# A change to a kernel

A Trainium2 kernel in raw Bass. Each change is traced through the code before it is run; then its result is given, and at the end why.

## The inputs

From the reference program:

~~~python
D_MODEL = 1024
BATCH = 1
SEQ = 512
DEPTH = 1
DEC_BATCH = 8
DEC_SEQ = 8
PAST_LEN = 4096
PAGE_SIZE = 128
N_META = 16
D_LRU = 1024
LRU_BLOCKS = 16
LRU_BW = D_LRU // LRU_BLOCKS
LRU_CONV = 4
LRU_C = 8.0
ML_HEADS = 4
D_ML = 1024
ML_DH = D_ML // ML_HEADS
MLSTM_CHUNK = 64
D_FF = 2816
FFN_CONV = 3
N_IN = D_LRU + 4 * D_ML + 2 * ML_HEADS + 2 * D_MODEL
EPS = 1e-6
kernel_name = "hawk_mlstm_parallel_gated_convffn_step"
~~~

The reference program's inputs, by name, type and shape:

~~~text
x_prompt: float32 [1, 512, 1024]
x_sample: float32 [8, 8, 1024]
state_lru_conv: float32 [1, 8, 3, 1024]
state_lru_h: float32 [1, 8, 1024]
state_mlstm_C: float32 [1, 8, 4, 256, 256]
state_mlstm_n: float32 [1, 8, 4, 256]
state_mlstm_m: float32 [1, 8, 4]
state_ffn_conv: float32 [1, 8, 2, 5632]
meta_tokens: float32 [16, 1024]
norm1_g: float32 [1, 1024]
w_in: float32 [1, 1024, 7176]
b_in: float32 [1, 7176]
lru_conv_w: float32 [1, 4, 1024]
lru_conv_b: float32 [1, 1024]
lru_w_r: float32 [1, 16, 64, 64]
lru_b_r: float32 [1, 1024]
lru_w_i: float32 [1, 16, 64, 64]
lru_b_i: float32 [1, 1024]
lru_lambda: float32 [1, 1024]
mlstm_head_g: float32 [1, 1024]
w_branch_a: float32 [1, 1024, 1024]
w_branch_b: float32 [1, 1024, 1024]
w_out: float32 [1, 1024, 1024]
norm2_g: float32 [1, 1024]
w_up: float32 [1, 1024, 5632]
ffn_conv_w: float32 [1, 3, 5632]
ffn_conv_b: float32 [1, 5632]
w_down: float32 [1, 2816, 1024]
final_g: float32 [1024]
~~~

## The kernel

This version passes the check below. Parts that the changes do not touch are left out, as marked.

~~~python
import numpy as np
import concourse.bass as bass
from concourse import mybir
from contextlib import ExitStack
F32 = mybir.dt.float32
F32R = mybir.dt.float32r
ALU = mybir.AluOpType
ACT = mybir.ActivationFunctionType
AX = mybir.AxisListType
ds = bass.ds
D = 1024
P = 128
KT = D // P
SEQ, META = 512, 16
TP = SEQ + META
NB, LS = 8, 8
T = TP + NB * LS
M0 = META - 2
HALF = M0 + 2 * P
BEGIN = 512 - HALF
HALF_D = T // 2
TD = T - META
TT = -(-T // P)
LAST = T - (TT - 1) * P
# ... lines 25 to 30 left out
HK = FF // P // 2
# ... lines 32 to 40 left out
COL_GA = COL_F + HEADS
COL_GB = COL_GA + D
C_N1, C_N2, C_BIN, C_BGA, C_BGB, C_CW, C_CB, C_BR, C_BI = 0, 8, 16, 56, 64, 72, 104, 112, 120
C_LAM, C_HG, C_H0 = 128, 136, 144
C_NS, C_FCB, C_FG = 256, 320, 364
# ... lines 46 to 48 left out
NROW = 15
COL_GROUPS = ((0, 8), (8, NROW))
ROWS = [128, 80, 116, 88, 44, 96, 96] + [88] * 8
B_GATE, B_U, B_GA, B_HEAD0, B_WA = 0, 1, 9, 17, 25
# ... lines 53 to 57 left out
B_HALF = 2 * HK + 8
B_END = B_FFN + 2 * B_HALF
T_COLS = 0
T_XN = 1
XN = 16
T_COLS2 = T_XN + XN
# ... lines 64 to 69 stand in the diff
    f, part = n % 8, n // 8
    return (f, 0, SPLIT) if part == 0 else (f, SPLIT, T)
PARTS = (1, 2, 0, 3)
TILES, T_NEXT = {}, T_HEAD0
for h_ in range(-1, HEADS):
    names = [("proj", h_ + 1, n_) for n_ in range(8)]
    for name_ in names:
        TILES[name_] = T_NEXT
        T_NEXT += 1
# ... lines 79 to 88 stand in the diff
UGR = LW - 1 + LS
UW = US + UGR * NB
# ... lines 91 to 98 left out
TW = TT * P
PAIR = 2 * LS
# ... lines 101 to 113 left out
TB = 4 * T
SLOT = 4 * HK * P
WS = P + 16
# ... lines 117 to 122 left out
CV_N = SEQ + UG * NB
# ... lines 124 to 139 left out
        self.eng, self.sem, self.base, self.n = eng, sem, 0, 0
# ... lines 141 to 146 left out
    def link(self, ins):
        self(ins)
        self.wait()
# ... lines 150 to 164 left out
def flat(ap):
    return ap.rearrange("p o t -> p (o t)")
def hybrid_layer(nc, a, o):
    w_in, b_in = a["w_in"][0], a["b_in"][0]
    ctx = ExitStack()
    with ctx:
        base = 16512
        def sb(name, shape, off, dt=F32):
            return nc.alloc_sbuf_tensor_at(name, shape, dt, offset=base + off)
        def sem(name):
            return ctx.enter_context(nc.semaphore(name))
        o_a = 6 * SLOT
        o_c = o_a + 16 * TB + LINE
# ... lines 178 to 183 stand in the diff
        def shifted(name, off):
# ... lines 185 to 190 left out
        xh, xl = x_split[:, 0:8], x_split[:, 8:16]
# ... lines 192 to 207 stand in the diff
        k = head_slot("k", [P, 2, TW], 2 * TB)
        so = head_slot("sig_o", [P, 2, T], 2 * TB + 8 * TW)
# ... lines 210 to 255 left out
        xsq = sb("x_sq", [P, 2, T], o_c)
# ... lines 257 to 265 left out
        pr = sb("product", [P, TD], o_c + 3 * TB + 8 * D)
        whi3 = sb("whi_third", [P, HK * P], o_p - 2 * SLOT - 64, F32R)
# ... lines 268 to 275 stand in the diff
        def gate_rows_of(ap, j):
            return bass.AP(ap.tensor, ap.offset + 32 * j, [ap.ap[0], [HEADS, 2], [1, HEADS]])
        def spaced(w):
            return w[:, 0:KT * WS].rearrange("p (k m) -> p k m", m=WS)[:, :, 0:P]
        def packed(ap):
            return ap.rearrange("p (k m) -> p k m", m=P)
# ... lines 282 to 289 left out
        cols = sb("cols", [P, NROW * P], o_p)
        r = o_p + 512 * NROW
        ident = sb("ident", [P, P], r)
        ones = sb("ones", [P, P], r + 512)
# ... lines 294 to 300 left out
        misc = sb("misc", [P, 256], r + 288)
        cp = [cp0, sb("c_prompt1", [P, 2, VW], r + 1312)]
        ss, rms, eps, one = misc[:, 0:5], misc[:, 8:13], misc[:, 16:17], misc[:, 17:18]
# ... lines 304 to 309 stand in the diff
        gT = misc[:, 208:208 + 4 * TT]
        guard = misc[:, 228:228 + 4 * TT]
        nss, ng, rtok = misc[:, 144:149], misc[:, 152:157], misc[:, 160:165]
        wsum = misc[:, 168:170]
# ... lines 314 to 319 stand in the diff
        ring = ctx.enter_context(nc.psum_tensor("ring", [P, 2, 2, 512], F32))
        bank = ctx.enter_context(nc.psum_tensor("bank", [P, 4, 512], F32))
        wide = [ring[:, s].rearrange("p h t -> p (h t)") for s in range(2)]
# ... lines 323 to 330 left out
        def bank2(s):
            return bank[:, 2 * s:2 * s + 2].rearrange("p h t -> p (h t)")
        def of(z, t0=0, t1=T):
            return z[:, BEGIN + t0:BEGIN + t1]
        def of_down(z, t0, t1=T):
            return z[:, 512 - HALF_D + t0:512 - HALF_D + t1]
        def of_first(z, t0=0, t1=T):
# ... lines 338 to 343 stand in the diff
            s = ffn_bank(n)
            return wide[(T_FFN + s) % 2] if s < 2 else bank2(s - 2)
# ... lines 346 to 349 left out
        w_loaded = [sem("w_loaded0"), sem("w_loaded1")]
        w_hi, w_lo = sem("w_hi"), sem("w_lo")
        tile_done, tile_evicted = sem("tile_done"), sem("tile_evicted")
        x_in = [sem(f"x_in{i}") for i in range(TT)]
# ... lines 354 to 365 stand in the diff
        bd_in, negc_ready = sem("bd_in"), sem("negc_ready")
# ... lines 367 to 404 left out
        act_step, dve_step, pool_step = sem("act_step"), sem("dve_step"), sem("pool_step")
# ... lines 406 to 411 left out
        def _(sp):
            def kview(w, kt_):
                return w.rearrange("(k p) m -> p k m", p=P)
            def load(b, slot, src, c0, k0=0, kn=KT):
                sp.dma_start(stage[:, slot, 0:kn * P].rearrange("p (k m) -> p k m", m=P),
                             src.rearrange("(k p) m -> p k m", p=P)[:, k0:k0 + kn, c0]
                             ).then_inc(w_loaded[slot], 16)
# ... lines 419 to 427 left out
            def load_tile(dst, sems, i):
                if i == 0:
                    sp.dma_start(dst[0:META, 0], meta).then_inc(sems[0], 16)
                    sp.dma_start(dst[META:P, 0], xp[0:P - META]).then_inc(sems[0], 16)
                elif i < TT - 1:
                    sp.dma_start(dst[:, i], xp[P * i - META:P * i - META + P]).then_inc(sems[i], 16)
# ... lines 434 to 448 stand in the diff
                wr, wi = (a[n][0].rearrange("(p two) c d -> two c p d", two=2)[hf] for n in ("lru_w_r", "lru_w_i"))
# ... lines 450 to 455 stand in the diff
                    (2, 64, aview(a["ffn_conv_b"][0])), (2, 108, aview(a["final_g"])),
# ... lines 457 to 459 left out
                    (6, 0, a["state_lru_conv"][0, 4:8].rearrange("b j (f c) -> (b j f) c", c=P))))
# ... lines 461 to 473 stand in the diff
                return D * (1 + part) + DH * h + P * j
            def main_load(g):
                b = B_U + g
                sp.wait_ge(w_lo, b - 1)
                if g < 16:
                    c0 = P * g if g < 8 else COL_GA + P * (g - 8)
                    load(b, b % 2, w_in, slice(c0, c0 + P))
                elif g < 24:
                    c0 = head_col(g - 16)
# ... lines 483 to 485 left out
            def swap_halves(p):
                sp.wait_ge(conv_done, p + 1)
                if p >= 3:
                    sp.wait_ge(lru_ps, p - 1)
# ... lines 490 to 496 stand in the diff
                        swap_halves(p)
# ... lines 498 to 622 left out
            for j in (2, 3):
                sp.wait_ge(w_lo, B_WB + j - 1)
# ... lines 625 to 627 left out
            for n in range(C_SLOTS):
# ... lines 629 to 635 stand in the diff
                    sp.wait_ge(w_lo, b - 1)
                    load(b, (B_WB + j) % 2, wb, ds(256 * i + 128 * j, P))
# ... lines 638 to 688 left out
        def _(pool):
# ... lines 690 to 706 left out
            for b in range(NB):
                c0 = 2 * PAIR * (b // 2) + PAIR + LS * (b % 2)
# ... lines 709 to 717 left out
            def lo(b, slot, n):
                pool.wait_ge(w_hi, b)
                pool.tensor_tensor(spaced(wlo[:, slot]), packed(stage[:, slot, 0:n]), spaced(whi[:, slot]).bitcast(F32),
                                   ALU.subtract).then_inc(w_lo, 1)
            def los(b0, n, size):
# ... lines 723 to 750 stand in the diff
            st(pool.memset(vt[1][:, :, DH:VW], 1.0))
            st(pool.memset(q[0][:, :, 0:M0], 0.0))
# ... lines 753 to 756 left out
            pool.wait_ge(w_lo, B_WB + 2)
# ... lines 758 to 768 left out
        def _(act):
            st = Chain(act, act_step)
            def hi(b, slot, n, t, loaded):
                act.wait_ge(w_loaded[slot], loaded)
                if t is not None:
                    act.wait_ge(tile_done, t)
                act.activation(spaced(whi[:, slot]), packed(stage[:, slot, 0:n]), ACT.Copy).then_inc(w_hi, 1)
            def loads_of(b):
                return 16 * ((b + 1) // 2)
# ... lines 778 to 786 left out
            for r0, src in ((8, aview(a["norm2_g"][0])), (16, aview(b_in[0:5 * D])),
                            (56, aview(b_in[COL_GA:COL_GA + 2 * D]))):
                act.dma_start(rows[r0:r0 + src.shape[0], 0], src).then_inc(rows_in[0], 16)
            act.wait_ge(const_done, 1)
            st(act.activation(misc[:, 207:208], eps, ACT.Sqrt))
            for r0, src in ((72, a["lru_conv_w"][0].rearrange("j (f c) -> (j f) c", c=P)),
                            (104, aview(a["lru_conv_b"][0])), (112, aview(a["lru_b_r"][0])),
                            (120, aview(a["lru_b_i"][0]))):
                act.dma_start(rows[r0:r0 + src.shape[0], 0], src).then_inc(rows_in[0], 16)
            def square_tile(i):
                n = P if i < TT - 1 else LAST
# ... lines 798 to 804 stand in the diff
                if i % 2:
# ... lines 806 to 823 stand in the diff
                    ins = act.activation(cols[:, P * m:P * m + ROWS[m]],
                                         wide[t % 2][:, P * (m - m0):P * (m - m0) + ROWS[m]], ACT.Copy)
                    if m < m1 - 1:
                        st(ins)
                    else:
                        ins.then_inc(tile_evicted, 1)
            square_tile(0)
# ... lines 831 to 872 stand in the diff
                if p:
# ... lines 874 to 895 left out
            def lru_period(g):
                for p in range(8):
                    if LRU_EXP[p] == g:
                        lru_decay(p)
                if g == LRU_EXP[7]:
                    act.wait_ge(gate_abs, 1)
                    act.activation(gs[:, 2, :], gs[:, 2, :], ACT.Exp, scale=-1.0).then_inc(gate_exp, 1)
                for p in range(8):
                    if LRU_ROOT[p] == g:
                        lru_root(p)
                for p in range(8):
                    if LRU_TURN[p] == g:
                        lru_sigmoids(p)
                for p in range(8):
                    if LRU_SPLIT[p] == g:
# ... lines 911 to 917 stand in the diff
                act.wait_ge(tile_evicted, t)
                act.activation(u[:, g, US:UW].rearrange("p (b l) -> p b l", l=UGR)[:, :, LW - 1:],
                               of(z, TP).rearrange("p (b l) -> p b l", l=LS), ACT.Identity, bias=bias
                               ).then_inc(tile_evicted, 1)
            def main_hi(g):
                b = B_U + g + 2
                hi(b, b % 2, D, main_tile(g) + 1, loads_of(b))
# ... lines 925 to 927 left out
            def project(n):
                h, part, j = n // 8, PARTS[n % 8 // 2], n % 2
# ... lines 930 to 954 left out
            def spread(h):
# ... lines 956 to 958 left out
                for c in range(TT):
                    wc = wt[s][:, P * c:P * c + P]
                    act.activation(wc, wc, ACT.Exp, bias=gT[:, 4 * c + h:4 * c + h + 1]).then_inc(w_done, 1)
                act.wait_ge(eg_in[s], 16 * (h // 2 + 1))
                act.activation(ebcs[s][:, :], ebcs[s][:, :], ACT.Exp).then_inc(e_done, 1)
            def gate_evict():
                act.wait_ge(gate_rows_in, 48)
                act.wait_ge(gate_summed, 1)
# ... lines 967 to 978 stand in the diff
                elif g < 16:
                    f = g - 8
                    if f == 0:
                        act.wait_ge(x_spill, 16)
# ... lines 983 to 1139 left out
        def _(dve):
            st = Chain(dve, dve_step)
            stt, ts, tt, cpy = dve.scalar_tensor_tensor, dve.tensor_scalar, dve.tensor_tensor, dve.tensor_copy
            def mul_add(out, in0, scalar, in1, op0=ALU.mult, op1=ALU.add):
                return stt(out=out, in0=in0, scalar=scalar, in1=in1, op0=op0, op1=op1)
            def square_tile(i, count):
                n = P if i < TT - 1 else LAST
                dve.wait_ge(x_in[i], 16 if i < TT - 1 else 32)
# ... lines 1148 to 1204 stand in the diff
                st.link(dve.reciprocal(z2, z))
# ... lines 1206 to 1215 left out
            dve.wait_ge(tile_evicted, T_COLS2 + 1)
            st(ts(qb, cols[:, C_BIN + 8:C_BIN + 16], 1.0 / 16, None, ALU.mult))
            for g in range(2):
                hist = cols[:, C_LC[g]:C_LC[g] + 96].rearrange("p (b l f) -> p f b l", l=LW - 1, f=8)
                for b in range(4):
                    q0 = US + UGR * (4 * g + b)
                    st(cpy(u[:, :, q0:q0 + LW - 1], hist[:, :, b, :]))
# ... lines 1223 to 1231 stand in the diff
                st.link(ts(lam[4], L_, -1.0, 0.0, ALU.mult, ALU.max))
                st.link(tt(lam[4], lam[4], lam[1], ALU.add))
                ts(negc, lam[4], -LRU_C, None, ALU.mult).then_inc(negc_ready, 1)
                st(cpy(nst[:, 1:NS, :], cols[:, C_NS:C_NS + 64].rearrange("p (b n) -> p b n", n=8)))
            def conv(f):
                dve.wait_ge(tile_evicted, T_U + 1 + f)
# ... lines 1238 to 1317 left out
            def gates_inter():
                A, M = yy, s4
# ... lines 1320 to 1328 left out
                dve.memset(misc[:, 202:203], 0.0).then_inc(gates_ready, 1)
# ... lines 1330 to 1332 left out
            def evict_wa(f):
                t = T_WA + f
                dve.wait_ge(tile_done, t + 1)
                dve.wait_ge(tile_evicted, t)
# ... lines 1337 to 1342 stand in the diff
            dve.memset(vf[:, :, N0 + 4 * PAIR:N0 + 5 * PAIR], 0.0).then_inc(pad_zero, 1)
            for g in range(3, 24):
# ... lines 1345 to 1544 left out
            tt(spaced(wlo[:, b % 2]), packed(stage[:, b % 2, 0:D]), spaced(whi[:, b % 2]).bitcast(F32), ALU.subtract).then_inc(w_lo, 1)
            def wb_pair(i):
                for j in range(2):
                    f, t = 2 * i + j, T_WB + 2 * i + j
                    g_, m_ = gbs[:, ds(f, 1), M0:], merged[:, ds(f, 1), M0:]
                    dve.wait_ge(tile_done, t + 1)
                    dve.wait_ge(tile_evicted, t)
                    tt(flat(g_), of(wide[(T_WB + j) % 2], M0), flat(g_), ALU.mult).then_inc(tile_evicted, 1)
                    dve.wait_ge(tile_evicted, t + 1)
                    tt(flat(m_), flat(m_), flat(g_), ALU.add).then_inc(m_done, 1)
# ... lines 1555 to 1567 stand in the diff
                    r_ = resid[:, ds(f, 1), M0:]
                    dve.wait_ge(tile_done, t + 1)
                    tt(flat(r_), of(wide[(T_OUT + j) % 2], M0), flat(r_), ALU.add).then_inc(tile_evicted, 1)
                    dve.wait_ge(x2_hi, f + 1)
                    mul_add(flat(xl[:, ds(f, 1), M0:]), flat(r_), cols[:, ds(f + C_N2, 1)],
                            flat(xh[:, ds(f, 1), M0:]).bitcast(F32), ALU.mult, ALU.subtract).then_inc(x2_lo, 1)
# ... lines 1574 to 1677 left out
        def _(pe):
            def begin(t):
                if not isinstance(t, int) or t >= 2:
                    pe.wait_ge(tile_evicted, t - 1)
            def split_product(z, slot, kn, xh_, xl_, wait_k=None, ks=None, weight=None, m0=0):
                wh, wl = weight or (whi[:, slot], wlo[:, slot])
                for kk in ks or range(kn):
                    if wait_k:
                        wait_k(kk)
                    for m, (w, x) in enumerate(((wh, xh_), (wh, xl_), (wl, xh_))):
                        for t0, t1 in halves(m0):
                            x_ = x[:, kk, t0:t1] if t0 else early(x, kk, t1)
# ... lines 1690 to 1701 stand in the diff
            pe.transpose(ring_bank(3)[:, 0:8], rows[0:8, 0, :], ident[0:8, 0:8]).then_inc(tile_done, 1)
            def keep_clock(count):
                for _ in range(count):
                    pe.transpose(bank[:, 0, 0:P], ident[:, :], ident[:, :])
            keep_clock(10)
            def row_transposes(t, m0, m1):
                for m in range(m0, m1):
# ... lines 1709 to 1733 stand in the diff
                        last = pe.matmul(bank[32 * j:32 * j + 32, 2 + hf, 0:T // 2], gate_w[:, kk, :],
                                         x_raw[:, kk, T // 2 * hf:T // 2 * hf + T // 2], start=kk < 4, stop=kk >= 4,
                                         tile_position=(0, 32 * j), skip_group_check=True)
# ... lines 1737 to 1808 stand in the diff
                        for hf in range(2):
# ... lines 1810 to 1814 left out
                A, B = slice(0, BW), slice(BW, P)
                for hf in range(2):
                    c_ = slice(UH * hf, UH * hf + UH)
                    for g, k_, m_ in ((0, A, A), (0, B, B), (1, A, B), (1, B, A)):
                        x_ = us[p % 2][k_, c_] if g else uc[k_, p, c_]
# ... lines 1820 to 1832 stand in the diff
                    pe.wait_ge(w_lo, b + 1)
# ... lines 1834 to 1837 left out
                m0 = 0 if h < HEADS and PARTS[n // 2] in (1, 2) else M0
                last = split_product(wide[proj_slot(h, n)], b % 2, KT, xh, xl, ks=ks, m0=m0)
                if ks[-1] == KT - 1:
                    last.then_inc(tile_done, 1)
# ... lines 1842 to 2101 left out
~~~

## The check

Each version is built for the chip and then run in the instruction-level simulator with its race detector on. The run must end, and the outputs must be finite and agree with the reference within bounds. A version can fail by a data race, a semaphore race, a deadlock, NaN or inf, wrong values, a read of memory that it has not written, or a refusal by the build. The simulator fills memory that was never written with NaN and refuses most reads of bytes that still belong to an earlier tile.

## Change 1, to the kernel above

~~~diff
--- before.py
+++ after.py
@@ -64,6 +64,7 @@
 T_U = T_COLS2 + 2
 T_GA = T_U + 8
 T_HEAD0 = T_GA + 8
+RAW = 2
 SPLIT = 2 * P
 GATE_W = 32 + HEADS
 def job(n):
@@ -79,10 +80,10 @@
     if h_ < 0:
         T_WA = T_NEXT
         T_NEXT += 8
-LRU_TURN = (3, 6, 9, 11, 13, 15, 17, 19)
-LRU_EXP = (4, 7, 10, 12, 14, 16, 18, 20)
-LRU_ROOT = (5, 8, 12, 14, 16, 18, 21, 21)
-LRU_SPLIT = (6, 9, 13, 15, 17, 19, 22, 23)
+LRU_TURN = (4, 6, 9, 11, 13, 15, 17, 19)
+LRU_EXP = (5, 7, 10, 12, 14, 16, 18, 20)
+LRU_ROOT = (6, 8, 12, 14, 16, 18, 21, 21)
+LRU_SPLIT = (7, 9, 13, 15, 17, 19, 22, 23)
 LRU_SWAP = (0, 6, 7, 9, 12, 14, 16, 18)
 U0 = LW - 1
 US = U0 + TP
@@ -178,6 +179,7 @@
         o_b = o_c + 8 * TB
         o_h = o_b + 8 * TB
         o_p = o_h + 85568
+        SB_HEAD = 6 * TB + 10272 + 384
         stage = sb("stage", [P, 2, HK * P], 0)
         whi = sb("whi", [P, 2, HK * P], 2 * SLOT, F32R)
         wlo = sb("wlo", [P, 2, HK * P], 4 * SLOT, F32R)
@@ -192,16 +194,16 @@
         merged = sb("merged", [P, 8, T], o_c)
         hb = sb("hb", [P, 8, T], o_b)
         gs = sb("gate_scratch", [HEADS, 6, T], o_b)
-        sq_tok = [sb(f"sq_tok{j}", [P, D], o_b + 4 * D * j) for j in range(2)]
+        x_scaled = [sb(f"x_scaled{i}", [P, D], o_b + 4 * D * i if i < TT - 1 else o_h + SB_HEAD) for i in range(TT)]
         resid = sb("resid", [P, 8, T], o_b)
         x_raw = sb("x_raw", [P, 8, T], o_c)
-        diag = [sb(f"rms_diag{i}", [P, P], o_b + 8 * D + 512 * i) for i in range(TT)]
-        xn_full = [sb(f"xn_full{i}", [P, T - SPLIT], o_b + 8 * D + 512 * TT + 4 * (T - SPLIT) * i) for i in range(6)]
-        assert 8 * D + 512 * TT + 24 * (T - SPLIT) <= 8 * TB
+        assert 4 * D * (TT - 1) <= 7 * TB
         x_tok = sb("x_tok", [P, TT, D], o_h)
-        rrow = sb("rms_row", [P, T], o_h + 4 * D * TT)
-        SB = 6 * TB + 10272 + 384
-        assert 4 * D * TT + TB <= SB
+        SB = SB_HEAD
+        gate_w = sb("gate_w", [P, KT, 32], o_h + 4 * D * TT)
+        gate_sel = sb("gate_sel", [P, GATE_W], o_h + 4 * D * TT + 128 * KT)
+        assert 4 * D * TT + 128 * KT + 4 * GATE_W <= SB
+        rrow = sb("rms_row", [P, T], o_h + 8 * TB)
         def head_slot(name, shape, off):
             return [sb(f"{name}{s}", shape, o_h + SB * s + off) for s in range(2)]
         q = head_slot("q", [P, 2, T], 0)
@@ -268,8 +270,6 @@
         wlo3 = sb("wlo_third", [P, HK * P], o_p - SLOT - 64, F32R)
         assert r + 72 * UPT <= o_p - 2 * SLOT - 64
         gate_in_w = stage[:, 0, D + 296:D + 296 + 8 * KT].rearrange("p (k c) -> p k c", c=8)
-        gate_w = sb("gate_w", [P, KT, 32], o_p - 2 * SLOT - 64)
-        gate_sel = sb("gate_sel", [P, GATE_W], o_p - SLOT - 64)
         gate_z = sb("gate_z", [P, T], o_b + 7 * TB)
         def by_halves(ap):
             return ap.rearrange("p (h t) -> p h t", h=2)
@@ -304,6 +304,7 @@
         qb, negc = misc[:, 24:32], misc[:, 32:40]
         lam = [misc[:, 40 + 8 * n:48 + 8 * n] for n in range(6)]
         rmsf = misc[:, 104:109]
+        rinv = misc[:, 88:93]
         gbias = misc[0:HEADS, 112:114]
         mst = misc[0:HEADS, 120:128]
         mout = misc[0:HEADS, 128:137]
@@ -314,6 +315,7 @@
         ntmp = misc[:, 172:172 + 2 * NB].rearrange("p (b i) -> p b i", i=2)
         adram = nc.dram_tensor("decay_rows", [HEADS, TW], F32, kind="Internal").ap()
         xdram = nc.dram_tensor("x_turned", [P, 8 * T], F32, kind="Internal").ap()
+        rdram = nc.dram_tensor("rms_rows", [TW], F32, kind="Internal").ap()
         hdram = nc.dram_tensor("head_rows", [DH, TW], F32, kind="Internal").ap()
         kdram, vdram = (nc.dram_tensor(n_, [TW, DH], F32, kind="Internal").ap() for n_ in ("key_rows", "value_rows"))
         edram = nc.dram_tensor("inter_rows", [HEADS, T], F32, kind="Internal").ap()
@@ -338,6 +340,12 @@
             return z[:, SPLIT + t0:SPLIT + t1]
         def ring_bank(n):
             return ring[:, n % 4 // 2, n % 2]
+        def turned(n):
+            if n < 8:
+                return ring_bank(n // 2)[:, SPLIT * (n % 2):SPLIT * (n % 2) + SPLIT]
+            return ring_bank(n)[:, 0:T - SPLIT]
+        def first_z(g):
+            return bank2(g)[:, SPLIT - BEGIN:] if g < RAW else wide[(T_U + g) % 2]
         def halves(m0):
             return (m0, HALF), (HALF, T)
         def ffn_out(n):
@@ -354,12 +362,12 @@
         rows_in = [sem("rows_in0"), sem("rows_in1")]
         gate_rows_in, x2_in = sem("gate_in"), sem("x2_in")
         const_done, xn_hi = sem("const_done"), sem("xn_hi")
-        n1_in, gate_w_in, raw_done, diag_done, rb_psum, rb_ready, xn_lo, xn_lo_b, x_spill = (
-            sem("n1_in"), sem("gate_w_in"), sem("raw_done"), sem("diag_done"), sem("rb_psum"), sem("rb_ready"),
-            sem("xn_lo"), sem("xn_lo_b"), sem("x_spill"))
+        n1_in, gate_w_in, xn_lo, x_spill, rms_out = (
+            sem("n1_in"), sem("gate_w_in"), sem("xn_lo"), sem("x_spill"), sem("rms_out"))
+        rinv_done, xs_act, xs_dve, x_rescaled = sem("rinv_done"), sem("xs_act"), sem("xs_dve"), sem("x_rescaled")
         rms_done, x_sq = sem("rms_done"), sem("x_sq")
-        gate_sel_ready, gate_psum, gate_scaled, gate_summed, gate_evicted = (
-            sem("gate_sel_ready"), sem("gate_psum"), sem("gate_scaled"), sem("gate_summed"), sem("gate_evicted"))
+        gate_sel_ready, gate_psum, gate_copied, gate_summed, gate_evicted = (
+            sem("gate_sel_ready"), sem("gate_psum"), sem("gate_copied"), sem("gate_summed"), sem("gate_evicted"))
         lam_abs, lam_exp, gate_abs, gate_exp, gates_ready = (
             sem("lam_abs"), sem("lam_exp"), sem("gate_abs"), sem("gate_exp"), sem("gates_ready"))
         us_in = [sem("us_in0"), sem("us_in1")]
@@ -434,15 +442,17 @@
                 else:
                     sp.dma_start(dst[0:TAIL, i], xp[SEQ - TAIL:SEQ]).then_inc(sems[i], 16)
                     sp.dma_start(dst[TAIL:LAST, i], xs).then_inc(sems[i], 16)
-            for i in range(TT):
+            for i in range(2):
                 load_tile(x_tok, x_in, i)
+            load(1, 1, w_in, slice(0, P))
+            for i in range(2, TT):
+                load_tile(x_tok, x_in, i)
+            load(2, 0, w_in, slice(P, 2 * P))
             sp.dma_start(gate_in_w, w_in.rearrange("(k p) m -> p k m", p=P)[:, :, COL_I:COL_I + 2 * HEADS]
                          ).then_inc(gate_w_in, 16)
-            load(1, 1, w_in, slice(0, P))
             def params(arrived, group):
                 for rtile, r0, src in group:
                     sp.dma_start(rows[r0:r0 + src.shape[0], rtile], src).then_inc(arrived, 16)
-            load(2, 0, w_in, slice(P, 2 * P))
             sp.wait_ge(bd_zero, 1)
             for hf in range(2):
                 lo_, hi_ = slice(BW * hf, BW * hf + BW), slice(BW - BW * hf, 2 * BW - BW * hf)
@@ -450,6 +460,8 @@
                 sp.dma_start(bd[0][lo_, :, lo_], wr).then_inc(bd_in, 16)
                 sp.dma_start(bd[1][lo_, 0:1, lo_], wi[:, 0:1]).then_inc(bd_in, 16)
                 sp.dma_start(bd[1][hi_, 1:8, lo_], wi[:, 1:8]).then_inc(bd_in, 16)
+            sp.wait_ge(w_lo, 1)
+            load(3, 1, w_in, slice(2 * P, 3 * P))
             params(rows_in[1], ((1, 0, aview(a["lru_lambda"][0])), (1, 8, aview(a["mlstm_head_g"][0])),
                     (1, 16, a["state_lru_h"][0].rearrange("b (f c) -> (b f) c", c=P)),
                     (2, 0, a["state_mlstm_n"][0].rearrange("b h (i c) -> (b h i) c", c=P)),
@@ -461,13 +473,18 @@
             sp.dma_start(rows[0:2 * UPT, 7:7 + NB],
                          a["state_ffn_conv"][0].rearrange("b j (f c) -> (j f) b c", c=P)).then_inc(rows_in[1], 16)
             sp.wait_ge(w_lo, 2)
-            load(3, 1, w_in, slice(2 * P, 3 * P))
+            load(4, 0, w_in, slice(3 * P, 4 * P))
             sp.wait_ge(const_done, 2)
             sp.dma_start(gbias[:, 0:1], b_in[COL_I:COL_F].rearrange("(h o) -> h o", o=1)).then_inc(gate_rows_in, 16)
             sp.dma_start(gbias[:, 1:2], b_in[COL_F:COL_GA].rearrange("(h o) -> h o", o=1)).then_inc(gate_rows_in, 16)
             with nc.allow_non_contiguous_dma(reason="32 single values"):
                 sp.dma_start(mst, a["state_mlstm_m"][0].rearrange("b h -> h b")).then_inc(gate_rows_in, 16)
-            sp.wait_ge(raw_done, XN)
+            sp.wait_ge(rms_done, TT)
+            with nc.allow_non_contiguous_dma(reason="one value per token"):
+                sp.dma_start(rdram.rearrange("(i p) -> p i", p=P), rms).then_inc(rms_out, 16)
+            sp.wait_ge(w_lo, 3)
+            load(5, 1, w_in, slice(4 * P, 5 * P))
+            sp.wait_ge(tile_evicted, T_XN + XN)
             sp.dma_start(xdram, flat(x_raw[:, :, :])).then_inc(x_spill, 16)
             def head_col(n):
                 h, part, j = n // 8, PARTS[n % 8 // 2], n % 2
@@ -490,7 +507,7 @@
                 sp.dma_start(us[p % 2][0:BW, :], uc[BW:P, p]).then_inc(us_in[p % 2], 16)
                 sp.dma_start(us[p % 2][BW:P, :], uc[0:BW, p]).then_inc(us_in[p % 2], 16)
             for g in range(1, 28):
-                if g > 2:
+                if g > 4:
                     main_load(g)
                 for p in range(1, 8):
                     if LRU_SWAP[p] == g:
@@ -629,7 +646,9 @@
                 sp.wait_ge(c_out[n], 16 * HEADS)
             sp.wait_ge(hb_lo, 8)
             sp.wait_ge(x_spill, 16)
+            sp.wait_ge(rms_out, 16)
             sp.dma_start(flat(resid[:, :, :]), xdram).then_inc(x2_in, 16)
+            sp.dma_start(rrow[:, :], rdram.rearrange("(o t) -> o t", o=1)[:, 0:T].to_broadcast([P, T])).then_inc(x2_in, 16)
             with sp.Fori(2, 4) as i:
                 for j in range(2):
                     b = B_WB + 2 * i + j
@@ -723,28 +742,23 @@
                 with pool.Fori(0, n // 2) as i:
                     for j in range(2):
                         lo(b0 + 2 * i + j, (b0 + j) % 2, size)
-            def xn_low(n):
-                f, t0, t1 = job(n)
-                pool.wait_ge(xn_hi, n + 1)
-                pool.tensor_tensor(xl[:, f, t0:t1], xn_full[n % 6][:, 0:t1 - t0], xh[:, f, t0:t1].bitcast(F32),
-                                   ALU.subtract).then_inc(xn_lo, 1)
-            xn_low(0)
-            xn_low(1)
+            lo(1, 1, D)
+            lo(2, 0, D)
+            pool.wait_ge(w_hi, 3)
+            pool.tensor_tensor(spaced(wlo3), packed(stage[:, 1, 0:D]), spaced(whi3).bitcast(F32), ALU.subtract
+                               ).then_inc(w_lo, 1)
             pool.wait_ge(gate_w_in, 16)
             pool.wait_ge(tile_evicted, T_COLS + 1)
             pool.tensor_tensor(gate_w[:, :, 0:2 * HEADS], gate_in_w,
                                cols[:, C_N1:C_N1 + KT].rearrange("p (k o) -> p k o", o=1).to_broadcast([P, KT, 2 * HEADS]),
                                ALU.mult).then_inc(w_lo, 1)
-            for n in range(2, 8):
-                xn_low(n)
             sel_ = gate_sel[:, :]
             sel = bass.AP(sel_.tensor, sel_.offset, [sel_.ap[0], [32, 2], [1, HEADS]])
             st.link(pool.tensor_tensor(sel, gate_rows_of(ident[:, :], 0), gate_rows_of(ident[:, :], 1), ALU.add))
             st.link(pool.tensor_tensor(sel, sel, gate_rows_of(ident[:, :], 2), ALU.add))
             pool.tensor_tensor(sel, sel, gate_rows_of(ident[:, :], 3), ALU.add).then_inc(gate_sel_ready, 1)
-            pool.wait_ge(w_lo, 2)
-            lo(2, 0, D)
-            los(3, B_WA + 5, D)
+            lo(4, 0, D)
+            los(5, B_WA + 3, D)
             pool.wait_ge(lru_h, 8)
             pool.wait_ge(lru_ps, 8)
             st(pool.memset(vt[0][:, :, DH:VW], 1.0))
@@ -798,7 +812,7 @@
                 act.wait_ge(x_in[i], 32 if i in (0, TT - 1) else 16)
                 if i:
                     st.wait()
-                st(act.activation(sq_tok[0][0:n, :], x_tok[0:n, i], ACT.Square, accum_out=ss[0:n, i:i + 1]))
+                st(act.activation(x_scaled[i][0:n, :], x_tok[0:n, i], ACT.Square, accum_out=ss[0:n, i:i + 1]))
                 st.wait()
             def rms_of(i):
                 n = P if i < TT - 1 else LAST
@@ -806,18 +820,20 @@
                     act.wait_ge(x_sq, i // 2 + 1)
                 act.activation(rms[0:n, i:i + 1], ss[0:n, i:i + 1], ACT.Sqrt, scale=1.0 / D,
                                bias=eps[0:n]).then_inc(rms_done, 1)
-            def raw_copy(n):
-                f, t0, t1 = job(n)
-                act.wait_ge(tile_done, T_XN + n + 1)
-                act.activation(x_raw[:, f, t0:t1], ring_bank(n)[:, 0:t1 - t0], ACT.Copy).then_inc(raw_done, 1)
-            def row_copy(part):
-                t0, t1 = (0, SPLIT) if part == 0 else (SPLIT, T)
-                act.wait_ge(rb_psum, part + 1)
-                act.activation(rrow[:, t0:t1], bank[:, 3 - part, 0:t1 - t0], ACT.Copy).then_inc(rb_ready, 1)
+            def scale_tile(i):
+                n = P if i < TT - 1 else LAST
+                act.wait_ge(rinv_done, i + 1)
+                act.activation(x_scaled[i][0:n, :], x_tok[0:n, i], ACT.Copy, scale=rinv[0:n, i:i + 1]).then_inc(xs_act, 1)
             def xn_high(n):
                 f, t0, t1 = job(n)
-                act.wait_ge(tile_evicted, T_XN + n + 1)
-                act.activation(xh[:, f, t0:t1], xn_full[n % 6][:, 0:t1 - t0], ACT.Copy).then_inc(xn_hi, 1)
+                act.wait_ge(tile_done, T_XN + (n + 1 if n >= 8 else n // 2 * 2 + 2))
+                act.activation(xh[:, f, t0:t1], turned(n), ACT.Copy, scale=cols[:, C_N1 + f:C_N1 + f + 1]
+                               ).then_inc(xn_hi, 1)
+            def x_copy(n):
+                f, t0, t1 = job(n)
+                act.wait_ge(xn_lo, n + 1)
+                act.wait_ge(tile_evicted, T_XN + n)
+                act.activation(x_raw[:, f, t0:t1], turned(n), ACT.Copy).then_inc(tile_evicted, 1)
             def columns(t, m0, m1):
                 act.wait_ge(tile_done, t + 1)
                 for m in range(m0, m1):
@@ -831,42 +847,38 @@
             rms_of(0)
             act.wait_ge(tile_done, T_COLS + 1)
             act.activation(cols[:, C_N1:C_N1 + 8], ring_bank(3)[:, 0:8], ACT.Copy).then_inc(tile_evicted, 1)
-            for n in range(4):
-                raw_copy(n)
+            scale_tile(0)
             rms_of(1)
-            row_copy(0)
+            hi(1, 1, D, None, 16)
+            for n in range(8):
+                xn_high(n)
             square_tile(2)
             rms_of(2)
-            for n in range(2):
-                xn_high(n)
-                raw_copy(n + 4)
+            hi(2, 0, D, None, loads_of(2))
+            rms_of(3)
             square_tile(4)
             rms_of(4)
-            rms_of(3)
-            for n in (2, 3):
-                xn_high(n)
-                raw_copy(n + 4)
-            hi(1, 1, D, None, 16)
-            row_copy(1)
-            xn_high(4)
-            xn_high(5)
-            raw_copy(8)
-            raw_copy(9)
-            xn_high(6)
-            xn_high(7)
-            raw_copy(10)
-            raw_copy(11)
-            for n in range(8, 12):
-                xn_high(n)
-                raw_copy(n + 4)
-            for n in range(12, XN):
-                xn_high(n)
-            hi(2, 0, D, None, loads_of(2))
+            scale_tile(2)
+            scale_tile(4)
+            xn_high(8)
+            xn_high(9)
+            x_copy(8)
+            xn_high(10)
+            x_copy(9)
+            xn_high(11)
+            act.wait_ge(w_loaded[1], loads_of(3))
+            act.activation(spaced(whi3), packed(stage[:, 1, 0:D]), ACT.Copy).then_inc(w_hi, 1)
+            x_copy(11)
+            xn_high(12)
+            xn_high(13)
+            x_copy(12)
+            xn_high(14)
+            xn_high(15)
+            x_copy(14)
+            x_copy(15)
             for n in range(2):
                 act.wait_ge(tile_evicted, T_COLS2 + n)
                 columns(T_COLS2 + n, *COL_GROUPS[n])
-            act.wait_ge(lam_abs, 1)
-            act.activation(lam[0], lam[0], ACT.Exp, scale=-1.0).then_inc(lam_exp, 1)
             def hu(ap):
                 return ap.rearrange("p (h t) -> p h t", h=2)
             def lru_sigmoids(p):
@@ -911,7 +923,7 @@
                         lru_split(p)
             def evict_u(g):
                 t = T_U + g
-                z = bank2(0)[:, SPLIT - BEGIN:] if g == 0 else wide[t % 2]
+                z = first_z(g)
                 bias = cols[:, C_BIN + g:C_BIN + g + 1]
                 act.wait_ge(tile_done, t + 1)
                 st(act.activation(u[:, g, U0:US], of(z, 0, TP), ACT.Identity, bias=bias))
@@ -967,12 +979,20 @@
                 st(act.activation(by_halves(gs[:, 0, :]), bank[0:HEADS, 2:4, 0:T // 2], ACT.Identity, bias=gbias[:, 0:1]))
                 act.activation(by_halves(gs[:, 1, :]), bank[32:32 + HEADS, 2:4, 0:T // 2], ACT.Copy
                                ).then_inc(gate_evicted, 1)
-            for g in range(31):
-                if g:
-                    lru_period(g)
-                if g == 2:
+            for g in range(RAW):
+                evict_u(g)
+            hi(4, 0, D, T_U + 2, loads_of(4))
+            act.wait_ge(lam_abs, 1)
+            act.activation(lam[0], lam[0], ACT.Exp, scale=-1.0).then_inc(lam_exp, 1)
+            hi(5, 1, D, T_U + 1, loads_of(5))
+            act.wait_ge(gate_psum, 1)
+            act.activation(by_halves(gate_z[:, :]), bank[:, 2:4, 0:T // 2], ACT.Copy).then_inc(gate_copied, 1)
+            for g in range(RAW, 31):
+                lru_period(g)
+                if g == 3:
                     gate_evict()
-                main_hi(g)
+                if g > RAW:
+                    main_hi(g)
                 t = main_tile(g)
                 if g < 8:
                     evict_u(g)
@@ -1148,57 +1168,50 @@
                 dve.wait_ge(const_done, 2)
                 if count:
                     dve.wait_ge(x_sq, count)
-                stt(out=sq_tok[1][0:n, :], in0=x_tok[0:n, i], scalar=1.0, in1=x_tok[0:n, i], op0=ALU.mult,
+                stt(out=x_scaled[i][0:n, :], in0=x_tok[0:n, i], scalar=1.0, in1=x_tok[0:n, i], op0=ALU.mult,
                     op1=ALU.mult, accum_out=ss[0:n, i:i + 1]).then_inc(x_sq, 1)
-            def rms_diag(i, roots):
+            def invert(i):
                 n = P if i < TT - 1 else LAST
-                dve.wait_ge(rms_done, roots)
-                st.link(dve.reciprocal(rms[0:n, i:i + 1], rms[0:n, i:i + 1]))
-                ts(diag[i][0:n, 0:n], ident[0:n, 0:n], rms[0:n, i:i + 1], None, ALU.mult).then_inc(diag_done, 1)
-            def xn_scaled(n):
-                f, t0, t1 = job(n)
-                dve.wait_ge(rb_ready, n // 8 + 1)
-                dve.wait_ge(raw_done, n + 1)
-                if 6 <= n < 14:
-                    dve.wait_ge(xn_lo, n - 5)
-                elif n >= 14:
-                    dve.wait_ge(xn_lo_b, n - 13)
-                mul_add(xn_full[n % 6][:, 0:t1 - t0], ring_bank(n)[:, 0:t1 - t0], cols[:, C_N1 + f:C_N1 + f + 1],
-                        rrow[:, t0:t1], ALU.mult, ALU.mult).then_inc(tile_evicted, 1)
+                dve.wait_ge(rms_done, i + 1)
+                dve.reciprocal(rinv[0:n, i:i + 1], rms[0:n, i:i + 1]).then_inc(rinv_done, 1)
+            def scale_tile(i, c0, c1):
+                dve.wait_ge(rinv_done, i + 1)
+                dve.wait_ge(x_sq, i // 2 + 1)
+                ts(x_scaled[i][:, c0:c1], x_tok[:, i, c0:c1], rinv[:, i:i + 1], None, ALU.mult).then_inc(xs_dve, 1)
             def xn_low(n):
                 f, t0, t1 = job(n)
-                dve.wait_ge(xn_hi, n + 1)
-                tt(xl[:, f, t0:t1], xn_full[n % 6][:, 0:t1 - t0], xh[:, f, t0:t1].bitcast(F32), ALU.subtract
-                   ).then_inc(xn_lo_b, 1)
+                dve.wait_ge(xn_hi, n + 1 if n >= 8 else n // 2 * 2 + 2)
+                mul_add(xl[:, f, t0:t1], turned(n), cols[:, C_N1 + f:C_N1 + f + 1], xh[:, f, t0:t1].bitcast(F32),
+                        ALU.mult, ALU.subtract).then_inc(xn_lo, 1)
+            def pair_copy(q_):
+                dve.wait_ge(tile_evicted, T_XN + 2 * q_)
+                cpy(x_raw[:, 2 * q_:2 * q_ + 2, 0:SPLIT], ring_bank(q_).rearrange("p (f t) -> p f t", t=SPLIT)
+                    ).then_inc(tile_evicted, 2)
+            def x_copy(n):
+                f, t0, t1 = job(n)
+                dve.wait_ge(tile_evicted, T_XN + n)
+                cpy(x_raw[:, f, t0:t1], turned(n)).then_inc(tile_evicted, 1)
             st.link(dve.memset(bd[0][:, :, :], 0.0))
             dve.memset(bd[1][:, :, :], 0.0).then_inc(bd_zero, 1)
             dve.wait_ge(const_done, 2)
-            rms_diag(0, 1)
+            invert(0)
             square_tile(1, 0)
-            rms_diag(1, 2)
-            dve.wait_ge(tile_evicted, T_XN)
-            for n in range(4):
-                xn_scaled(n)
+            invert(1)
+            scale_tile(1, 0, 4 * P)
+            scale_tile(1, 4 * P, D)
+            for n in range(8):
+                xn_low(n)
             square_tile(3, 1)
-            rms_diag(2, 3)
-            rms_diag(3, 5)
-            rms_diag(4, 5)
-            for n in range(4, 8):
-                xn_scaled(n)
-            dve.wait_ge(w_hi, 1)
-            dve.wait_ge(w_lo, 1)
-            tt(spaced(wlo[:, 1]), packed(stage[:, 1, 0:D]), spaced(whi[:, 1]).bitcast(F32), ALU.subtract).then_inc(w_lo, 1)
-            xn_scaled(8)
-            xn_scaled(9)
-            xn_low(8)
-            xn_scaled(10)
-            xn_low(9)
-            xn_scaled(11)
-            for n in range(10, 14):
+            invert(2)
+            for q_ in range(4):
+                pair_copy(q_)
+            invert(3)
+            invert(4)
+            scale_tile(3, 0, D)
+            for n in range(8, XN):
                 xn_low(n)
-                xn_scaled(n + 2)
-            for n in (14, 15):
-                xn_low(n)
+                if n in (10, 13):
+                    x_copy(n)
             st(dve.memset(u[:, :, 0:LW - 1], 0.0))
             def log1p_first(y, z, z2, p):
                 st.link(ts(z, y, 2.0, None, ALU.add))
@@ -1223,9 +1236,8 @@
             def lru_rates():
                 L_ = cols[:, C_LAM:C_LAM + 8]
                 mul_add(lam[0], L_, -1.0, L_, ALU.mult, ALU.max).then_inc(lam_abs, 1)
-                dve.wait_ge(gate_psum, 1)
-                dve.wait_ge(rb_ready, 2)
-                tt(by_halves(gate_z[:, :]), bank[:, 2:4, 0:T // 2], by_halves(rrow[:, :]), ALU.mult).then_inc(gate_scaled, 1)
+            def lru_rates_rest():
+                L_ = cols[:, C_LAM:C_LAM + 8]
                 dve.wait_ge(lam_exp, 1)
                 log1p_first(*lam[0:4])
                 log1p_rest(*lam[0:4])
@@ -1337,6 +1349,7 @@
                 tt(merged[:, f, M0:], of(wide[t % 2], M0), merged[:, f, M0:], ALU.mult).then_inc(tile_evicted, 1)
             lru_rates()
             conv(0)
+            lru_rates_rest()
             conv(1)
             st(dve.memset(k[0][:, :, N0 + 4 * PAIR:N0 + 5 * PAIR], 0.0))
             st.wait()
@@ -1555,13 +1568,17 @@
                     dve.wait_ge(m_hi, f + 1)
                     tt(flat(ml[:, ds(f, 1), M0:]), flat(m_), flat(mh[:, ds(f, 1), M0:]).bitcast(F32), ALU.subtract
                        ).then_inc(m_lo, 1)
+                dve.wait_ge(x2_in, 32)
+                for j in range(2):
+                    r_ = resid[:, ds(2 * i + j, 1), M0:]
+                    tt(flat(r_), flat(r_), rrow[:, M0:], ALU.mult).then_inc(x_rescaled, 1)
             for n in range(C_SLOTS):
                 dve.wait_ge(c_out[n], 16 * HEADS)
             dve.wait_ge(cp_out, 16 * HEADS)
             with dve.Fori(0, 4) as i:
                 wb_pair(i)
             dve.wait_ge(tile_evicted, T_OUT)
-            dve.wait_ge(x2_in, 16)
+            dve.wait_ge(x_rescaled, 8)
             def out_pair(i):
                 for j in range(2):
                     f, t = 2 * i + j, T_OUT + 2 * i + j
@@ -1690,12 +1707,9 @@
                             last = pe.matmul(of(z, t0 or -2, t1), w[:, kk * WS:kk * WS + P], x_,
                                              start=kk == 0 and m == 0, stop=kk == kn - 1 and m == 2)
                 return last
-            def gemm(b, t, bslot, tslot, kn, xh_, xl_, wait_k=None, m0=M0, free=None):
+            def gemm(b, t, bslot, tslot, kn, xh_, xl_, wait_k=None, m0=M0):
                 pe.wait_ge(w_lo, b + 1)
-                if free is None:
-                    begin(t)
-                else:
-                    pe.wait_ge(tile_evicted, free)
+                begin(t)
                 split_product(wide[tslot], bslot, kn, xh_, xl_, wait_k, m0=m0).then_inc(tile_done, 1)
             pe.wait_ge(const_done, 2)
             pe.wait_ge(n1_in, 16)
@@ -1709,25 +1723,26 @@
                     last = pe.transpose(wide[t % 2][:, P * (m - m0):P * (m - m0) + ROWS[m]],
                                         rows[0:ROWS[m], m, :], ident[0:ROWS[m], 0:ROWS[m]])
                 last.then_inc(tile_done, 1)
-            def turn(n, tiles):
+            def turn(n, i):
                 f, t0, t1 = job(n)
-                for i in tiles:
-                    m = P if i < TT - 1 else LAST
-                    pe.wait_ge(x_in[i], 32 if i in (0, TT - 1) else 16)
-                    last = pe.transpose(ring_bank(n)[:, P * i - t0:P * i - t0 + m], x_tok[0:m, i, P * f:P * f + P],
-                                        ident[0:m, 0:m])
-                return last
-            def part_step(z, M, step, wh, wl, kk, part):
+                m = P if i < TT - 1 else LAST
+                return pe.transpose(turned(n)[:, P * i - t0:P * i - t0 + m], x_scaled[i][0:m, P * f:P * f + P],
+                                    ident[0:m, 0:m])
+            def raw_step(g, part, kk, products=range(3)):
                 f, t0, t1 = job(8 * part + kk)
-                pe.wait_ge(xn_lo_b if part else xn_lo, kk + 1)
-                for m, (w, x) in enumerate(((wh, xh), (wh, xl), (wl, xh))):
-                    last = pe.matmul(of_first(z, t0, t1)[0:M], w[:, step * kk:step * kk + M], x[:, f, t0:t1],
+                slot = (B_U + g) % 2
+                pe.wait_ge(w_hi, g + 1)
+                pe.wait_ge(xn_lo, 8 * part + kk + 1)
+                for m in products:
+                    if m == 2:
+                        pe.wait_ge(w_lo, g + 1)
+                    w, x = ((whi, xh), (whi, xl), (wlo, xh))[m]
+                    last = pe.matmul(of_first(bank2(g), t0, t1), w[:, slot, WS * kk:WS * kk + P], x[:, f, t0:t1],
                                      start=kk == 0 and m == 0, stop=kk == KT - 1 and m == 2)
                 return last
             def gate_products():
-                pe.wait_ge(w_lo, 1)
-                pe.wait_ge(raw_done, XN)
-                pe.wait_ge(rb_ready, 2)
+                pe.wait_ge(w_lo, 4)
+                pe.wait_ge(tile_evicted, T_U + 2)
                 for hf in range(2):
                     for kk in range(KT):
                         j = kk % 4
@@ -1737,72 +1752,73 @@
                 last.then_inc(gate_psum, 1)
             def gate_sums():
                 pe.wait_ge(gate_sel_ready, 1)
-                pe.wait_ge(gate_scaled, 1)
+                pe.wait_ge(gate_copied, 1)
                 for hf in range(2):
                     last = pe.matmul(bank[0:GATE_W, 2 + hf, 0:T // 2], gate_sel[:, :],
                                      gate_z[:, T // 2 * hf:T // 2 * hf + T // 2], start=True, stop=True)
                 last.then_inc(gate_summed, 1)
-            def first_step(part, kk):
-                pe.wait_ge(w_lo, 2)
-                return part_step(bank2(0), P, WS, whi[:, 1], wlo[:, 1], kk, part)
-            for n in range(4):
-                if n == 3:
-                    keep_clock(4)
+            keep_clock(16)
+            pe.wait_ge(xs_act, 1)
+            for n in range(8):
+                if n == 6:
                     pe.wait_ge(tile_evicted, T_COLS + 1)
-                turn(n, [0])
-            for n in range(4):
-                turn(n, [1]).then_inc(tile_done, 1)
-            def rms_rows(part):
-                tiles = range(2) if part == 0 else range(2, TT)
-                for i in tiles:
-                    m = P if i < TT - 1 else LAST
-                    if i == 1:
-                        keep_clock(5)
-                    pe.wait_ge(diag_done, i + 1)
-                    last = pe.matmul(bank[:, 3 - part, P * (i - tiles[0]):P * (i - tiles[0]) + m], ones[0:m, :],
-                                     diag[i][0:m, 0:m], start=i == tiles[0], stop=True, skip_group_check=True)
-                last.then_inc(rb_psum, 1)
-            rms_rows(0)
-            keep_clock(6)
-            def next_turn(n, tiles):
-                pe.wait_ge(tile_evicted, T_XN + n - 3)
-                turn(n, tiles).then_inc(tile_done, 1)
-            def late_turn(n):
-                next_turn(n, range(2, TT))
-            for n in range(4, 8):
-                next_turn(n, range(2))
-            keep_clock(10)
-            rms_rows(1)
+                turn(n, 0)
+            keep_clock(12)
+            for n in range(8):
+                pe.wait_ge(xs_dve, n // 4 + 1)
+                turn(n, 1).then_inc(tile_done, 1)
+            keep_clock(4)
+            for kk in range(4):
+                raw_step(0, 0, kk, (0, 1))
+            for kk in range(4):
+                raw_step(0, 0, kk, (2,))
+            for kk in range(4, KT):
+                raw_step(0, 0, kk)
+            for kk in range(KT):
+                raw_step(1, 0, kk, (0, 1))
+            for kk in range(KT):
+                raw_step(1, 0, kk, (2,))
             for n in range(8, 12):
-                late_turn(n)
-            first_step(0, 0)
-            first_step(0, 1)
-            late_turn(12)
-            first_step(0, 2)
-            first_step(0, 3)
-            late_turn(13)
-            first_step(0, 4)
-            first_step(0, 5)
-            late_turn(14)
-            first_step(0, 6)
-            first_step(0, 7)
-            late_turn(15)
-            for kk in range(7):
-                first_step(1, kk)
-            pe.wait_ge(rows_in[0], 16 * 7)
-            pe.wait_ge(rows_in[1], 16 * 11)
-            pe.wait_ge(tile_evicted, T_COLS2)
-            for n in range(2):
-                row_transposes(T_COLS2 + n, *COL_GROUPS[n])
-            first_step(1, 7).then_inc(tile_done, 1)
-            gate_products()
+                pe.wait_ge(xs_act, 2)
+                pe.wait_ge(tile_evicted, T_XN + 2 * (n - 8) + 2)
+                turn(n, 2)
+            for n in range(8, 12):
+                pe.wait_ge(xs_dve, 3)
+                turn(n, 3)
+            for n in range(8, 12):
+                pe.wait_ge(xs_act, 3)
+                turn(n, 4).then_inc(tile_done, 1)
+            for kk in range(KT):
+                if kk == KT - 1:
+                    pe.wait_ge(rows_in[0], 16 * 7)
+                    pe.wait_ge(rows_in[1], 16 * 11)
+                    pe.wait_ge(tile_evicted, T_COLS2)
+                    for n in range(2):
+                        row_transposes(T_COLS2 + n, *COL_GROUPS[n])
+                for g in range(RAW):
+                    last = raw_step(g, 1, kk)
+                    if kk == KT - 1:
+                        last.then_inc(tile_done, 1)
+                if 1 <= kk <= 4:
+                    n = 11 + kk
+                    pe.wait_ge(tile_evicted, T_XN + n - 3)
+                    turn(n, 2)
+                    turn(n, 3)
+                    turn(n, 4).then_inc(tile_done, 1)
+            pe.wait_ge(w_lo, 3)
+            pe.wait_ge(tile_evicted, T_COLS2 + 1)
+            for kk in range(KT):
+                last = split_product(wide[(T_U + RAW) % 2], None, KT, xh, xl, ks=[kk], weight=(whi3[:, :], wlo3[:, :]))
+                if kk == 4:
+                    gate_products()
+            last.then_inc(tile_done, 1)
             def lru_gates(p):
                 pe.wait_ge(conv_done, p + 1)
                 if p:
                     pe.wait_ge(lru_sig, p)
                 else:
                     pe.wait_ge(bd_in, 96)
-                    pe.wait_ge(tile_evicted, T_U + 1)
+                    pe.wait_ge(tile_evicted, T_U + RAW)
                     pe.wait_ge(gate_evicted, 1)
                 if p == 0:
                     for g in range(2):
@@ -1820,13 +1836,12 @@
                         last = pe.matmul(bank[m_, 2 * g + hf, 0:UH], bd[g][k_, p, m_], x_, start=True, stop=True,
                                          tile_position=(k_.start, m_.start), skip_group_check=True)
                 last.then_inc(lru_ps, 1)
-            for g in range(1, 16):
+            for g in range(RAW + 1, 16):
                 if g in LRU_TURN:
                     lru_gates(LRU_TURN.index(g))
-                elif g == 2:
+                elif g == 3:
                     gate_sums()
-                gemm(B_U + g, T_U + g, (B_U + g) % 2, (T_U + g) % 2, KT, xh, xl, m0=0 if g < 8 else M0,
-                     free=T_COLS2 + 2 if g == 1 else None)
+                gemm(B_U + g, T_U + g, (B_U + g) % 2, (T_U + g) % 2, KT, xh, xl, m0=0 if g < 8 else M0)
             def fill(h, n, ks=range(KT)):
                 b, t = (B_HEAD if h else B_HEAD0) + 8 * h + n, TILES["proj", h, n]
                 if ks[0] == 0:
~~~

### Trace

1. Inventory, in diff order.
- RAW=2; lru period 0 moves from g=3..6 to g=4..7.
- `sq_tok`, `diag` and `xn_full` go; `x_scaled[0..4]` arrives (four at o_b, one at o_h+SB_HEAD).
- `gate_w` and `gate_sel` move to o_h+20480; `rrow` moves to o_h+8*TB.
- `rinv` = misc 88:93. DRAM tensor `rdram`. Helpers `turned`, `first_z`. New semaphores.
- SP: loads 1 to 5 reordered, `rdram` store, later `x_spill`, `rrow` load.
- Pool: lows of blocks 1, 2, third, gate weights, 4, 5 onward.
- ACT and DVE: scale before the turn, x copies split between them, gate copy on ACT, `lru_rates` split.
- DVE: resid rescaled by rms. PE: pre-scaled turns, `raw_step` for g=0,1, g=2 from `whi3`/`wlo3`.

2. Space. T=592, TB=2368, SB=6*2368+10272+384=24864. `x_scaled[0..3]` end at 16384, below 7*TB=16576 where `gate_z` begins. `gate_w` takes o_h+20480..21504 and `gate_sel` ends at 21648. `x_scaled[4]` takes 24864..28960. `lam` ends at column 88, so `rinv` starts just behind it, and `rmsf` starts at 104. `spaced(whi3)` needs 1152 of 1408 elements. These fit.

3. Does the order of w_lo still match the blocks? Pool gives block 1→1, 2→2, 3→3, gate→4, block 4→5, so b+1 holds from block 4. `raw_step` waits g+1: block 1 at 1, block 2 at 2. Tile g=2 waits 3 and `gate_products` 4. `main_load(5)`: b=6 waits 5, so block 4 has left stage slot 0. load(3) waits 1, load(4) waits 2, load(5) waits 3. All match.

4. w_hi and loads. hi(1), hi(2), third, hi(4), hi(5) give 1..5, and Pool waits b each time. `loads_of(3)`=32 covers loads 1 and 3, `loads_of(4)`=32 covers 2 and 4, `loads_of(5)`=48. hi(4) overwrites slot 0 after T_U+2 (g=1 done); hi(5) overwrites slot 1 after T_U+1. `main_hi(3)` makes block 6 in slot 0 after tile 3, which used block 4. No weight is lost.

5. tile_done: cols 1, eight turns →9, turns 8..11 →13, turns 12..15 →17, columns →19, g=0,1 →21, g=2 →22. T_COLS2=17 and T_U=19 agree.

6. tile_evicted: cols 1. `pair_copy(q_)` waits 1,3,5,7 and adds 2, ending at 9. Does an increment of 2 break anything? No counter waiter needs the odd value. The Trainium skill's overview says compute semaphores increment by 1; a build limit against 2 is not shown, so a small doubt stays. ACT copies 8, 9 (→11), DVE 10 (→12), ACT 11, 12 (→14), DVE 13 (→15), ACT 14, 15 (→17). Each waits for exactly the previous count, so every increment is ordered.

7. Can two engines meet in a PSUM bank? n=0,1 share ring bank 0. `xn_high(0)` waits tile_done 3, so both turns are complete. `xn_low(0)` waits xn_hi 2, so ACT has left bank 0. PE turn 8 waits tile_evicted 3, after `pair_copy(0)`. For n=8 ACT's x_copy waits xn_lo 9, and DVE has then moved to bank 1. At n=12, PE waits T_XN+9=10, set by x_copy(8). At n=15, PE waits 13, set by x_copy(11). The PSUM page's bank × quadrant rule is kept.

8. Is there a cycle? PE kk=1 needs xn_lo 10, already reachable from turns 8..11, then turns 12. kk=4 needs xn_lo 13, from turn 12. kk=7 waits tile_evicted 17, reachable after turn 15 at kk=4. ACT between xn_high(11) and x_copy(11) waits for load 3, which needs w_lo 1 and the bd loads only. DVE invert(4) waits rms_done 5; ACT's rms_of(3) needs x_sq 2, which DVE issues before its waits on rms 3 and 4. No cycle shows.

9. Scaling. ACT's square into `x_scaled[i]` is waited before scaling overwrites it; DVE scale waits x_sq and rinv_done. xs_act 1,2,3 mean tiles 0,2,4, and xs_dve 1,2 are the halves of tile 1, 3 is tile 3. `turn` matches each. `xh = turned*n1` and `xl = turned*n1 - xh` agree mathematically with the old normalised product.

10. Accumulators. `of_first` puts part 0 at columns 256..512 (first bank) and part 1 at 512..848 (second), so a start per part clears only its own bank. `keep_clock` uses bank 0 only before g=0 starts. Tile g=2 goes to wide[1], last used by T_COLS2, and waits 18. g=3 goes to wide[0], waits 21. Gate products write banks 2,3 after T_U+2.

11. `dve.wait_ge(gate_psum, 1)` is removed before conv(0). Could a writer now overtake PE's reads of `x_raw`? The x_spill guard at GA tile 0 stands on ACT, after its own wait on gate_psum. Where `uc` and the lru scratch lie is left out, as is what may overlay `gate_sel` at o_h+21504 before PE reads it at g=3; Pool's head memsets follow lru_ps 8. The printed `k[0]` pad lies in 4736..9856, clear of it.

12. Gates: ACT copies after gate_psum, PE sums at g=3 wait gate_copied, ACT's evict waits gate_summed at g=3, and lru_gates(0) is at g=4 behind gate_evicted. `x_raw` already carries 1/rms, so dropping the rrow product is right.

13. rms path: SP waits rms_done 5 and stores `rms` whole, 128 rows by 5. Rows 80..127 of column 4 are never written by `rms_of`, as LAST=80. Is that a fault? Only tokens 0:592 are loaded back, so those values reach no output. Whether misc was filled at setup stands in left-out lines, so the store's legality rests there.

14. Late use: SP waits rms_out before loading `rrow`; DVE waits x2_in 32 and counts x_rescaled to 8 before T_OUT. resid=(x/rms)*rms restores x. SP's wait on hb_lo precedes without depending on this loop. What lies at o_h+8*TB then is left out.

15. Forecast. Counters, banks and algebra hold. The riskiest new access is the full-width `rms` store, possible only if misc was not filled; the hidden overlays and the increment of 2 are lesser doubts. The new bank sharing is closed by the wait on xn_hi `n // 2 * 2 + 2`. A pass is the more likely result.

Verdict before the run: it passes the check (chance of passing: 70 in 100).

### Result

The version failed with a data race.

~~~text
RaceCondition: Single-core race (core 0)
WRITE(cols_131) without proper synchronization with prior op READ(cols_131) which is Pool instruction #34, but this WRITE is only synchronized with Pool instructions through #32.
Prior Instruction I-910 :  PL TensorTensor wait:S[tile_evicted]>=1 out=[dt.float32@gate_w_64_set:[[256, 128], [32, 8], [1, 8]]] in=[dt.float32@stage_49_set+1320:[[2816, 128], [1, 64]], dt.float32@cols_131_set:[[1920, 128], [1, 8], [0, 8]]] op=AluOpType.mult  update:S[w_lo]++1
Current Instruction I-1195 : ACT Activation wait:S[tile_done]>=18 out=[dt.float32@cols_131_set:[[1920, 128], [1, 128]]] in=[dt.float32@ring_set+1024:[[2048, 128], [1, 128]], 0, 1, 0] func=ActivationFunctionType.Copy  update:S[act_step]++1
~~~

## Trying a fix

Pool #34 builds `gate_w`, reading `cols[:, C_N1:C_N1 + KT]`, columns 0 to 7; its completion takes `w_lo` to 4. ACT I-1195 is the first copy of `columns(T_COLS2, 0, 8)`, rewriting columns 0 to 127. It waits for `tile_done` 18. PE gets there having waited in `raw_step` only for `w_lo` 2, that is `lo(2, 0, D)`, Pool #32; the third block's low, #33, and #34 are not counted. Before the change the gate weights raised `w_lo` first. Moving them behind three lows set the fault off. A repair can put `w_lo` 4 before this copy. A PE wait before `row_transposes` would also do, but the ACT wait guards the write directly. DVE's readers of these columns are already covered: `x_copy(15)` waits for `xn_lo` 16.

~~~diff
--- before.py
+++ after.py
@@ -877,4 +877,5 @@
             x_copy(14)
             x_copy(15)
+            act.wait_ge(w_lo, 4)
             for n in range(2):
                 act.wait_ge(tile_evicted, T_COLS2 + n)
~~~

With ACT holding until `w_lo` 4, #34 has finished reading before columns 0 to 127 are replaced. Pool needs only `w_hi` 3, `gate_w_in` and `tile_evicted` 1 to reach it, all produced earlier, so no cycle arises; block 4 cannot raise the count sooner, as `hi(4)` comes later on ACT. No count changes. Hidden overlays on `gate_w`, `x_raw` or `rrow`, and the full-width `rms` store, may still show a second fault. Chance of passing: 62 in 100.

The patched version failed with a data race.

~~~text
RaceCondition: Single-core race (core 0)
WRITE(v_feat_99) without proper synchronization with prior op READ(wlo_third_124) which is PE instruction #218, but this WRITE is only synchronized with PE instructions through #194.
Prior Instruction I-4770 :  PE Matmult out=[dt.float32@ring_set+1536:[[2048, 128], [1, 322]]] in=[dt.float32r@x_split_52_set+2048:[[9474, 128], [1, 322]], dt.float32r@wlo_third_124_set+432:[[1408, 128], [1, 128]]] start_tensor_calc=False stop_tensor_calc=False tile_size=(128, 128) tile_position=(0, 0) 
Current Instruction I-2515 : DVE Memset wait:S[dve_step]>=37 out=[dt.float32@v_feat_99_set+608:[[1280, 128], [640, 2], [1, 16]]] mode=Const constant=0  update:S[pad_zero]++1
~~~

### A second try, on top of the first

The run shows the first cause right: the race on `cols` is gone, and another that it hid now shows. PE #218 still reads `wlo_third` from element 432, the block kk=3 of tile g=2, while DVE I-2515 clears the pad columns of `v_feat`, whose memory overlaps it. DVE reaches that memset after `conv(1)`, whose wait is `tile_evicted` T_U+2, the raw tiles g=0 and g=1; that orders it only behind PE #194. Formerly `gate_sel` held 36 columns at the start of that place; the change puts 1152 weight values there, read until tile g=2 ends. The repair can order the memset behind that tile's last product, whose `tile_done` count is T_U+3. The wait belongs before the memset, since the printed address is shared by design.

~~~diff
--- before.py
+++ after.py
@@ -1355,4 +1355,5 @@
             st(dve.memset(k[0][:, :, N0 + 4 * PAIR:N0 + 5 * PAIR], 0.0))
             st.wait()
+            dve.wait_ge(tile_done, T_U + RAW + 1)
             dve.memset(vf[:, :, N0 + 4 * PAIR:N0 + 5 * PAIR], 0.0).then_inc(pad_zero, 1)
             for g in range(3, 24):
~~~

`tile_done` 22 is raised by the last product of g=2, after every read of `whi3` and `wlo3`, so the memset follows them. PE needs for it only `w_lo` 4, `tile_evicted` 21 and earlier counts, none of which waits on this memset, so no cycle arises. The next convolution needs the evicted tile anyway. Remaining doubts are other hidden overlays, the late `rrow` place and the full-width `rms` store. Chance of passing: 62 in 100.

The patched version passed the check.

The pass confirms both waits together. Both faults are cured: each write follows the completion of the read it raced with; a chip run was not made. Given up is the overlap of ACT's column copies with the `gate_w` multiply, and of DVE's `vf` memset with tile g=2. "1152 weight values" is wrong: there are 1024 in each partition, in a slice of 1152 elements. "The printed address" is also wrong: `vf`'s offset is left out, so "shared by design" is a guess.

## Why change 1 failed

The rule comes from the messages: a write must be ordered after an earlier read of the same bytes by another engine.

For `cols`, at least two things protected the read before the change. The multiply was the first increment of `w_lo`, and PE waited for 2 before `row_transposes`; Pool's `xn_low(2)` to `xn_low(7)` also followed it, and PE waited for them through `xn_lo`. Both copies of the norm columns carry the same rows, so the read would likely give the same values on a chip (not run), although the Trainium skill's page on the architecture calls unsynchronised concurrent access a real hazard.

For `wlo3`, the rule is the same, but the bytes hold weights and the write is zeros. Before the change tile g=2 read `wlo[:, (B_U + 2) % 2]`, a different buffer, so the early pad memset needed no order behind that tile.

The trace in hindsight. Step 3 recorded the gate multiply as `w_lo` 4 but checked the count only for the loads and the readers of weights, `gate_w` among them. It never asked who overwrites the operand `cols[:, C_N1:C_N1 + KT]`. Step 5 counted `tile_done` through the columns without checking which bytes `columns` writes, and step 15 then declared the counters sound. Comparing the waits ahead of `row_transposes` with the reader's count gives the first race.

Step 2 checked that the spaced weights fit inside `whi3`, and step 4 concluded "No weight is lost" after looking only at overwrites by other weights. Neither asked what else shares the bytes of the third buffers, which now hold the weights of tile g=2. Step 11 tested the `k[0]` pad and passed over the `vf` pad memset beside it. The offset of `vf` is left out, so the overlap itself could not be read from the printed code; that the one printed wait of `conv(1)` stops at tile g=1 could be. The rest of `conv` is left out too, so only the message shows that no other wait there covers tile g=2.

Step 15 also ranked the risks wrongly, since the patched version keeps both the full-width `rms` store and the increment of 2 and passes, while a hidden overlay, a lesser doubt there, held the second fault. In step 6 the values that no printed waiter needs are the even ones between; the waits are for 1, 3, 5, 7 and 9.

To carry over. When a reader is moved later in its engine's queue or its counter value changes, recheck every later writer of its operands, including one that rewrites the same values, against the count that the writer's chain really waits for. When a buffer comes into use at a new time, do the same for every tile that shares its bytes.
